# A change to a kernel

A Trainium2 kernel in Tile. Each change is traced through the code before it is run; then its result is given, and at the end why.

## The inputs

From the reference program:

~~~python
D_MODEL = 1024
BATCH = 1
SEQ = 2048
DEPTH = 2
DEC_BATCH = 8
DEC_SEQ = 16
PAST_LEN = 512
CHUNK = 64
N_MIXERS = 2
N_GDN = (DEPTH + 1) // 2
N_DIFF = DEPTH // 2
RMS_EPS = 1e-6
F32 = jnp.float32
GDN_HEADS = 8
GDN_DK = 128
GDN_DV = 128
GDN_QK_WIDTH = GDN_HEADS * GDN_DK
GDN_WIDTH = GDN_HEADS * GDN_DV
CONV_WIDTH = 4
GDN_CONV_CH = 2 * GDN_QK_WIDTH + GDN_WIDTH
GDN_IN = GDN_CONV_CH + GDN_WIDTH + 2 * GDN_HEADS
DIFF_HEADS = 8
DIFF_QK_DIM = 64
DIFF_V_DIM = 2 * DIFF_QK_DIM
DIFF_QK_WIDTH = DIFF_HEADS * 2 * DIFF_QK_DIM
DIFF_WIDTH = DIFF_HEADS * DIFF_V_DIM
DIFF_IN = 2 * DIFF_QK_WIDTH + 2 * DIFF_WIDTH
Q_BLOCK = 128
ROPE_THETA = 10000.0
kernel_name = "hybrid_gdn_diffattn_stream_step"
_drawn_inputs = setup_inputs
def setup_inputs(seed: int = 0) -> dict:
    key = jax.random.key(seed)
    ks = iter(jax.random.split(key, 32))
    def nrm(shape, s=1.0):
        return jax.random.normal(next(ks), shape, F32) * s
    def unif(shape, lo, hi):
        return jax.random.uniform(next(ks), shape, F32, lo, hi)
    dt = jnp.exp(unif((N_GDN, GDN_HEADS), math.log(1e-3), math.log(1e-1)))
    return {
        "x_prompt": nrm((BATCH, SEQ, D_MODEL)),
        "x_sample": nrm((DEC_BATCH, DEC_SEQ, D_MODEL)),
        "c_prompt": nrm((BATCH, D_MODEL)),
        "c_sample": nrm((DEC_BATCH, D_MODEL)),
        "state_gdn": nrm((N_GDN, DEC_BATCH, GDN_HEADS, GDN_DK, GDN_DV), 0.1),
        "cache_conv": nrm((N_GDN, DEC_BATCH, CONV_WIDTH - 1, GDN_CONV_CH)),
        "cache_k": nrm((N_DIFF, DEC_BATCH, PAST_LEN, DIFF_HEADS, 2 * DIFF_QK_DIM)),
        "cache_v": nrm((N_DIFF, DEC_BATCH, PAST_LEN, DIFF_HEADS, DIFF_V_DIM)),
        "norm_pre": 1.0 + nrm((DEPTH, D_MODEL), 0.02),
        "norm_post": 1.0 + nrm((DEPTH, D_MODEL), 0.02),
        "w_ada": nrm((DEPTH, D_MODEL, 3 * D_MODEL), 0.5 * D_MODEL ** -0.5),
        "b_ada": nrm((DEPTH, 3 * D_MODEL), 0.02),
        "w_in_gdn": nrm((N_GDN, D_MODEL, GDN_IN), D_MODEL ** -0.5),
        "conv_gdn": nrm((N_GDN, CONV_WIDTH, GDN_CONV_CH), CONV_WIDTH ** -0.5),
        "a_log_gdn": jnp.log(unif((N_GDN, GDN_HEADS), 1.0, 16.0)),
        "dt_bias_gdn": dt + jnp.log(-jnp.expm1(-dt)),
        "onorm_gdn": 1.0 + nrm((N_GDN, GDN_DV), 0.02),
        "w_out_gdn": nrm((N_GDN, GDN_WIDTH, D_MODEL), GDN_WIDTH ** -0.5),
        "w_in_diff": nrm((N_DIFF, D_MODEL, DIFF_IN), D_MODEL ** -0.5),
        "lam_q1": nrm((N_DIFF, DIFF_QK_DIM), 0.1),
        "lam_k1": nrm((N_DIFF, DIFF_QK_DIM), 0.1),
        "lam_q2": nrm((N_DIFF, DIFF_QK_DIM), 0.1),
        "lam_k2": nrm((N_DIFF, DIFF_QK_DIM), 0.1),
        "subln_diff": 1.0 + nrm((N_DIFF, DIFF_V_DIM), 0.02),
        "w_out_diff": nrm((N_DIFF, DIFF_WIDTH, D_MODEL), DIFF_WIDTH ** -0.5),
    }
def setup_inputs(seed=0):
    import zlib
    import numpy as np
    out = dict(_drawn_inputs(seed))
    spreads = {}
    factors = {'norm_post': 6.86,
     'onorm_gdn': 8.0,
     'lam_q1': 8.0,
     'lam_k1': 8.0,
     'lam_q2': 6.655,
     'lam_k2': 8.0,
     'subln_diff': 8.0}
    for name, (base, spread) in spreads.items():
        noise = np.random.default_rng([zlib.crc32(name.encode()), seed]).standard_normal(out[name].shape)
        drawn = base * np.exp(spread * noise) if base else spread * noise
        out[name] = jnp.asarray(drawn.astype(out[name].dtype))
    for name, factor in factors.items():
        out[name] = (out[name] * factor).astype(out[name].dtype)
    return out
~~~

## The kernel

This version passes the check below. Parts that the changes do not touch are left out, as marked.

~~~python
import math
from contextlib import ExitStack
import numpy as np
import concourse.bacc as bacc
import concourse.bass as bass
import concourse.tile as tile
from concourse import mybir
from concourse._compat import with_exitstack
from concourse.bass_utils import run_bass_kernel_spmd
F32 = mybir.dt.float32
F32R = mybir.dt.float32r
U32 = mybir.dt.uint32
# ... lines 13 to 15 left out
PSUM = bass.MemoryType.PSUM
DRAM = bass.MemoryType.DRAM
P = 128
# ... lines 19 to 30 left out
def _layout():
    off = 0
    for name, n in (("ident", 128), ("bmask", 8), ("eo", 2), ("sum4", 16), ("utri", 128), ("utri16", 128), ("blk16", 128),
                    ("lev", 64 * len(LEVELS)), ("half", 128), ("neg", 128), ("neg16", 128),
# ... lines 35 to 39 left out
def _constants():
# ... lines 41 to 56 left out
    for i, m in enumerate(LEVELS):
# ... lines 58 to 63 left out
    put("half", hm)
# ... lines 65 to 69 left out
def _rope_tables(seq):
    half = 32
    inv = np.float32(1.0) / (10000.0 ** (np.arange(half) / half)).astype(np.float32)
# ... lines 73 to 77 left out
class Weave:
# ... lines 79 to 93 left out
    def __init__(self, tc, kept):
# ... lines 95 to 103 left out
        self.places = {}
# ... lines 105 to 194 left out
    def spawn(self, gen, prio=0.0):
        t = dict(gen=gen, at=0.0, by=None, eng="pe", wait=None, take=None, prio=-prio, n=self.n)
        if self.cur:
            t["at"], t["by"] = self.cur["at"], self.cur["by"]
        self.n += 1
        self.streams.append(t)
    def phase(self):
        self.ev = {k: t for k, t in self.ev.items() if k[0] == "w"}
        self.places = {k: p for k, p in self.places.items() if k == (id(self.kept), "wz") or k[:2] in ("wq", "hT")}
    def done(self, key):
        self.ev[key] = self.cur["at"], self.cur["by"]
# ... lines 206 to 208 left out
    def tile(self, pool, shape, dtype, tag, bufs, eng="pe"):
        places = self.places.setdefault((id(pool), tag), [(0.0, None)] * bufs)
        k = yield Weave._Take(places, eng, range(bufs))
        t = pool.tile(shape, dtype, name=f"{tag}{k}", bufs=1)
        self.held[id(t)] = ([(places, k)], t)
        return t
    def hold(self, tiles, tag, eng="pe", among=None, span=1):
        places = self.places.setdefault(tag, [(0.0, None)] * len(tiles))
        k = yield Weave._Take(places, eng, among or range(len(tiles)))
        for i in range(1, span):
            yield Weave._Take(places, eng, (k + i,))
        self.held[id(tiles[k])] = ([(places, k + i) for i in range(span)], tiles[k])
        return tiles[k]
    def keep(self, tag, make, eng="pe"):
        places = self.places.setdefault(tag, [(0.0, None)])
        yield Weave._Take(places, eng, (0,))
        t = make()
        self.held[id(t)] = ([(places, 0)], t)
        return t
    def free(self, *tiles):
        for t in tiles:
            t = getattr(t, "t", t)
            for places, k in self.held.pop(id(t))[0]:
                assert places[k] is None
                places[k] = self.cur["at"], self.cur["by"]
    class _Take:
        def __init__(self, places, eng, among):
            self.places, self.eng, self.among = places, eng, among
        def free(self):
            return [k for k in self.among if self.places[k] is not None]
    def run(self):
        while self.streams:
            best, bk = None, None
            for t in self.streams:
# ... lines 243 to 247 left out
                if t["take"] is not None:
# ... lines 249 to 251 left out
                    r = max(r, min(self.when(t["take"].places[k], t["eng"]) for k in free))
# ... lines 253 to 262 left out
            if t["take"] is not None:
                p = t["take"].places
# ... lines 265 to 286 left out
def body(ctx, tc, I, O):
# ... lines 288 to 298 left out
    HALVES = [groups_of(first), groups_of(second)]
    where = {t: (gi, i) for half in HALVES for gi, ts in enumerate(half) for i, t in enumerate(ts)}
# ... lines 301 to 308 left out
    psB = ctx.enter_context(tc.tile_pool(name="psB", bufs=2, space=PSUM))
    turn = dict(A=0, B=0, st=0)
    W = Weave(tc, wpool)
    v, s, g, sy, pe = W.v, W.s, W.g, W.sy, W.pe
# ... lines 313 to 334 left out
    W.parts[wq.tensor.name] = 2 * KT * P
# ... lines 336 to 351 left out
    def bankB():
        turn["B"] ^= 1
        return psB.tile([P, 512], F32, name=f"bB{turn['B']}", bufs=1)
# ... lines 355 to 427 left out
    def vectors_in(ap):
# ... lines 429 to 437 left out
        for i, nm in enumerate(("lam_q1", "lam_k1", "lam_q2", "lam_k2")):
# ... lines 439 to 457 left out
    def load(key, w, ranges, kind):
# ... lines 459 to 465 left out
        def part(k, st, src):
# ... lines 467 to 477 left out
            if left[0] == 0:
                W.done(key)
# ... lines 480 to 490 left out
    def ada_load(key, l, f, hh, pool=None):
# ... lines 492 to 494 left out
        for k4 in range(0, KT, 4):
# ... lines 496 to 501 left out
            W.done(key + (k4,))
# ... lines 503 to 514 left out
    def ada_end(l, f, hh, bank, pa):
# ... lines 516 to 534 left out
        W.done(("w", "A", l, f, hh))
# ... lines 536 to 545 left out
    def hT_of(half, gi, eng="s"):
        n = len(HALVES[half][gi]) * P
        own = gi == len(HALVES[half]) - 1
        pool = tails[half] if own else hpool
        return (yield from W.keep(f"hT{gi}" + (f"_{half}" if own else ""), lambda: pool.tile(
# ... lines 551 to 565 left out
    def h_parts(l, half, gi, xs, pool):
        left = dict(x=KT, h=KT)
        hT = hTs[l, half, gi] = yield from hT_of(half, gi)
        for kt in range(KT):
            W.spawn(h_part(l, half, gi, kt, xs, hT, pool, left), 2)
    def h_part(l, half, gi, kt, xs, hT, pool, left):
        tiles = HALVES[half][gi]
# ... lines 573 to 576 left out
        ps = yield from W.tile(psB, [P, 512], F32, "bB", 2)
# ... lines 578 to 588 left out
        getattr(W, e).tensor_tensor(out=hT[:, 1, kt, 0:n], in0=ht[:, 0:n], in1=hT[:, 0, kt, 0:n].bitcast(F32),
                                    op=ALU.subtract)
        W.free(ht)
        left["h"] -= 1
        if left["h"] == 0:
            W.done(("w", "h", l, half, gi))
# ... lines 595 to 609 left out
            v.tensor_tensor(out=h3, in0=p3, in1=adaA[:, l, kt, 1:9, None].broadcast_to([P, NB, DS]), op=ALU.mult)
            v.tensor_tensor(out=h3, in0=h3, in1=adaB[:, l, kt, 1:9, None].broadcast_to([P, NB, DS]), op=ALU.add)
    def tok(hT, i):
        return lambda kt: (hT[:, 0, kt, i * P:(i + 1) * P], hT[:, 1, kt, i * P:(i + 1) * P])
    def out_loads(l, hi_):
        w = I[("w_out_gdn", "w_out_diff")[l]][0]
        return [(("w", "out", l, hi_, i), w, [(i * 256, 256)], k)
                for i, k in enumerate((("wide", 0, 2), (0, 2, "wide"))[l])]
    def start(half, pool, nx):
        xs = {}
        def rows(gi, t, left):
            yield from scale_rows(xs[t], pool)
            left.remove(t)
            if not left:
                yield from h_parts(0, half, gi, xs, pool)
        for gi, tiles in enumerate(HALVES[half]):
            left = set(tiles)
            for t in tiles:
                x = xs[t] = yield from W.tile(pool, [P, D], F32, "xn", nx, "sy")
                sy.dma_start(x, x_rows[t])
                W.spawn(rows(gi, t, left), 3)
    def first_start(pool):
        W.phase()
        todo = [("w", "ada", 0, f, hh) for hh in range(2) for f in (1, 0)]
        def ada():
            for i, x in enumerate(todo):
                yield from ada_load(x, *x[2:], pool)
                if i == 0:
                    W.spawn(start(0, pool, 8), 3)
        def apply():
            for x in todo:
                yield from ada_apply(x, *x[2:], lambda: W.tile(psA, [P, 512], F32, "bA", 2))
        W.spawn(ada(), 2)
        W.spawn(apply(), 3)
        def loads():
            yield (todo[-1] + (4,),)
            yield from load_all(gdn_loads(0)[:4])
        W.spawn(loads(), 0)
        W.run()
        W.ordered = False
    def turn_over(l, half, t, c0, n, o, z, bank, left):
        gi, i = where[t]
        gT = gTs[l, half, gi]
        dst = (slice(c0 // P, (c0 + n) // P), slice(i * P, (i + 1) * P))
        sy.dma_start(o[:, 0:n], og[l][t][:, c0:c0 + n])
        if z is not None:
            sy.dma_start(z[:, 0:n], zg[l][t][:, c0:c0 + n])
            e = W.either(n)
            yield e
            getattr(W, e).tensor_tensor(out=o[:, 0:n], in0=o[:, 0:n], in1=z[:, 0:n], op=ALU.mult)
            W.free(z)
        ps = yield from bank()
        for k in range(n // P):
            pe.transpose(ps[:, k * P:(k + 1) * P], o[:, k * P:(k + 1) * P], ident)
        W.free(o)
        p3 = ps[:, 0:n].rearrange("p (k c) -> p k c", c=P)
        yield "s"
        s.copy(gT[:, 0, dst[0], dst[1]], p3)
        yield "v"
        v.tensor_tensor(out=gT[:, 1, dst[0], dst[1]], in0=p3, in1=gT[:, 0, dst[0], dst[1]].bitcast(F32),
                        op=ALU.subtract)
        W.free(ps)
# ... lines 672 to 682 stand in the diff
                    z = None
                    if zg[l][t] is not None:
                        z = yield from places[1]()
                    W.spawn(turn_over(l, half, t, c0, min(step, D - c0), o, z, bank, left), 2)
    def out_proj(l, hi_, groups, pool, psO, ahead):
        W.phase()
# ... lines 689 to 694 stand in the diff
        banks = [bankA(), bankA()] + [psO.tile([P, 512], F32, name=f"bO{i}", bufs=1) for i in range(4)]
        cr = pool.tile([P, D], F32, name="crow", bufs=1)
        cs = pool.tile([P, D], F32, name="crows", bufs=1) if S_T in alltiles else None
        def new(shape, tag, bufs, eng):
            return W.tile(pool, shape, F32, tag, bufs, eng)
        def loads():
            yield from load_all(out_loads(l, hi_))
            yield from load(wkey(3), I[("w_out_gdn", "w_out_diff")[l]][0], [(768, 256)],
                            Wide(pool.tile([P, 2, KT, 256], F32R, name="wx", bufs=1)))
            yield from load_all(ahead)
        def projections():
            for t in alltiles:
                gi, i = where[t]
                yield ("w", "gT", l, t),
                gT = gTs[l, hi_, gi]
                halves = []
                for hh in range(2):
                    ps = yield from W.hold(banks, "A")
                    halves.append(ps)
                    for i2 in range(2):
                        key = wkey(2 * hh + i2)
                        yield (key,)
                        yield from mm3s(ps[:, i2 * 256:i2 * 256 + 256], tok(gT, i), slots[key].cols(0, 256))
                        if t == alltiles[-1] and 2 * hh + i2 < 3:
                            W.free(slots[key])
                        yield 0
                if t == groups[gi][-1]:
                    W.free(gT)
                W.spawn(residual(t, halves), 1)
                yield 0
        def residual(t, halves):
            gi = where[t][0]
            x = xs[t] = yield from new([P, D], "x", 3 if more else 5, "sy")
            sy.dma_start(x, x_rows[t] if l == 0 else x1d[t])
            ss = tiny.tile([P, 2], F32, name="ss2", bufs=4)
            for hh in range(2):
                yield "s"
                jk = pool.tile([P, 512], F32, name="jk", bufs=1)
                s.activation(out=jk, in_=halves[hh], func=AF.Square, accum_out=ss[:, hh:hh + 1])
            yield "v"
            sst = tiny.tile([P, 1], F32, name="sst")
            v.tensor_tensor(out=sst, in0=ss[:, 0:1], in1=ss[:, 1:2], op=ALU.add)
            yield "g"
            r = tiny.tile([P, 1], F32, name="rs")
            g.tensor_scalar(r, sst, 1.0 / D, EPS, op0=ALU.mult, op1=ALU.add)
            g.tensor_tensor(out=r, in0=r, in1=cpow[:, 0:1], op=ALU.pow)
# ... lines 741 to 747 stand in the diff
                yield e
                getattr(W, e).tensor_tensor(out=x[:, c], in0=x[:, c], in1=ro, op=ALU.add)
                W.free(ro)
            sy.dma_start(x1d[t] if l == 0 else y_rows[t], x)
            if l > 0:
                W.free(x)
                return
            yield from scale_rows(x, pool)
            left[gi] -= 1
            if left[gi] == 0:
                yield from h_parts(1, hi_, gi, xs, pool)
        def gates_in():
            yield "sy"
            sy.dma_start(cr, crow[l, 0:1].broadcast_to([P, D]))
            if cs is not None:
                for b in range(NB):
                    yield "sy"
# ... lines 765 to 770 stand in the diff
        W.run()
    def gdn_loads(hi_):
        return [(("w", "gdn", hi_, typ, h), w_gdn, [(typ * 1024 + h * P, P)], "narrow")
                for h in range(H) for typ in (1, 0, 2)]
    def mm3s(out, a, b, step=1):
        for kt in range(KT):
            ah, al = a(kt)
            bh, bl = b(kt)
            pe.matmul(out, ah, bh, start=kt == 0, stop=False)
            pe.matmul(out, ah, bl, start=False, stop=False)
            pe.matmul(out, al, bh, start=False, stop=kt == KT - 1)
            if kt % step == step - 1 and kt < KT - 1:
                yield 0
    def gdn_heads(hi_, tiles_of, pool, psC, psD, ahead):
        last = hi_ == len(HALVES) - 1
        NX, NWF, NE, NV, NK, NN = ((2, 2, 5, 1, 4, 4), (3, 2, 5, 1, 5, 5))[hi_]
        W.phase()
        NGr = len(tiles_of)
        first_tt = [sum(len(t) for t in tiles_of[:i]) for i in range(NGr)]
        banks = [bankB(), bankB()] + [p.tile([P, 512], F32, name=f"b{i}", bufs=1) for p in (psC, psD) for i in range(2)]
        def bank(eng="pe"):
            return W.hold(banks, "banks", eng)
        def new(shape, tag, bufs, eng):
            return W.tile(pool, shape, F32, tag, bufs, eng)
        if hi_ == 0:
            v.memset(tailsP, 0.0)
        U, gates = {}, {}
        h_in = [hTs[0, hi_, gi] for gi in range(NGr)]
        uses = [2] * NGr
        rows_left = {t: H + 4 for ts in tiles_of for t in ts}
        def used_h(gi):
            uses[gi] -= 1
            if uses[gi] == 0:
                W.free(h_in[gi])
# ... lines 805 to 811 stand in the diff
        for Y in Ys:
            g.memset(Y, 0.0)
        if hi_ == 0:
            for _, a in areas:
                for i in range(3):
                    sy.dma_start(a[2 * i:2 * i + 2, 0:4096].rearrange("t (p c) -> t p c", c=64),
                                      Ys[0].rearrange("p t c -> p (t c)")[:, 0:64])
        extras = [("w", "z", hi_, blk) for blk in range(4)]
        if hi_ == 0:
            extras[1:1] = [("w", "ada", 0, 2, hh) for hh in range(2)] + \
                [("w", "ada", 1, f, hh) for f in range(3) for hh in range(2)]
        def loads():
            yield from load_all(gdn_loads(hi_) + ahead[1:])
        def other_loads():
            for x in extras:
                if x[1] == "ada":
                    yield from ada_load(x, *x[2:])
                else:
                    yield from load(x, w_gdn, [(3072 + x[3] * WN, WN)], "wide")
            yield from load_all(ahead[:1])
        def others():
            for x in extras:
                if x[1] == "ada":
                    yield from ada_apply(x, *x[2:], bank)
                    continue
                yield (x,)
                for gi, tiles in enumerate(tiles_of):
                    for i, t in enumerate(tiles):
                        ps = yield from bank()
                        yield from mm3s(ps[:, 0:WN], tok(h_in[gi], i), slots[x].cols(0, WN))
                        W.spawn(gate_out(t, x[3], ps))
                        yield 0
                    if x == extras[-1]:
                        used_h(gi)
                W.free(slots[x])
        def projections():
            for h in range(H):
                for gi, tiles in enumerate(tiles_of):
                    n = len(tiles) * P
                    yield ("w", "h", 0, hi_, gi),
                    d = U[h, gi] = dict(left=len(tiles))
                    for typ in (1, 0, 2):
                        key = "w", "gdn", hi_, typ, h
                        yield (key,)
                        ps = yield from W.tile(psA, [P, 512], F32, "bA", 2)
                        yield from mm3s(ps[:, 0:n], slots[key].cols(0, P),
                                        lambda kt: (h_in[gi][:, 0, kt, 0:n], h_in[gi][:, 1, kt, 0:n]))
                        if gi == NGr - 1:
                            W.free(slots[key])
                        W.spawn(conv(h, gi, typ, ps, d), 1)
                        W.spawn((queries, keys, values)[typ](h, gi, d), 2)
                        yield 0
                    if h == H - 1:
                        used_h(gi)
        def cached():
            for c8 in range(0, 24, KT):
                t = yield from new([P, NB, P], "S0", 1, "sy")
                rows = t.rearrange("p b e -> p (b e)")[0:24]
                sy.dma_start(rows, I["cache_conv"][0].rearrange("b j c -> (b j) c")[:, c8 * P:(c8 + KT) * P])
                yield "pe"
                ps = yield from bank()
                for i in range(KT):
                    pe.transpose(ps[:, i * 24:(i + 1) * 24], rows[:, i * P:(i + 1) * P], ident[0:24, 0:24])
# ... lines 875 to 878 left out
            W.done(("cc",))
        def gate_columns():
            ab = pool.tile([P, MAXT, 2 * H], F32, name="ab", bufs=1)
            for gi, tiles in enumerate(tiles_of):
# ... lines 883 to 905 left out
        def gate_values(ab):
            alltiles = [t for ts in tiles_of for t in ts]
# ... lines 908 to 971 left out
            if sp < nt:
# ... lines 973 to 982 left out
                for i, src in enumerate((eG, neG)):
# ... lines 984 to 986 left out
            W.done(("gates",))
# ... lines 988 to 994 left out
        def conv(h, gi, typ, ps, d):
            tiles = tiles_of[gi]
# ... lines 997 to 1002 left out
            d[nm] = yield from new([P, 384], nm, NV if typ == 2 else NK, "s")
# ... lines 1004 to 1017 left out
            W.done(("tail", h, gi, typ))
# ... lines 1019 to 1039 left out
            W.done(("conv", h, gi, typ))
# ... lines 1041 to 1050 left out
        def keys(h, gi, d):
            tiles = tiles_of[gi]
# ... lines 1053 to 1062 left out
            W.done(("sq", h, gi))
            kd = d["kd"] = yield from new([P, 384], "kd", NK, "s")
# ... lines 1065 to 1081 left out
            W.done(("hn", h, gi))
# ... lines 1083 to 1086 left out
            W.done(("kd", h, gi))
        def decay(h, gi, d):
            tiles = tiles_of[gi]
# ... lines 1090 to 1099 left out
            W.done(("E", h, gi))
        def values(h, gi, d):
            nt = len(tiles_of[gi])
# ... lines 1103 to 1112 left out
            W.done(("nv", h, gi))
        def queries(h, gi, d):
            nt = len(tiles_of[gi])
# ... lines 1116 to 1127 left out
            W.done(("qk", h, gi))
# ... lines 1129 to 1136 left out
        def blocks(area, nl):
# ... lines 1138 to 1159 left out
            for m in (4, 8):
                def corner(a, s_, r, c):
                    return at(a, s_ * 2 * m * 17 + r * m * 16 + c * m, (16, m), (1, m))
                def product(A, B, out):
                    for i in range(8 // m):
                        v.tensor_tensor(out=at(T, i * m ** 3, (m * m, m), (m, m), (1, m)),
                                        in0=A[i][:, :, None, :].broadcast_to([nl, m, m, m]),
                                        in1=B[i].rearrange("p k c -> p c k")[:, None].broadcast_to([nl, m, m, m]),
# ... lines 1168 to 1178 left out
        def inverse(h, gi, d):
            nt = len(tiles_of[gi])
# ... lines 1181 to 1186 left out
            W.done(("xq", h, gi))
# ... lines 1188 to 1190 left out
            for e, r in enumerate((h0, h1)):
# ... lines 1192 to 1194 left out
            for e, r in enumerate((h0, h1)):
# ... lines 1196 to 1223 left out
            g.tensor_tensor(out=Wf[:, 0:nt].rearrange("p t (a c) -> p t a c", c=64),
                            in0=Wt[:, 0:nt, None, :].broadcast_to([P, nt, 2, 64]),
                            in1=C("half").rearrange("p (a c) -> p a c", c=64)[:, None].broadcast_to([P, nt, 2, 64]),
# ... lines 1227 to 1243 left out
            W.done(("inv", h, gi))
# ... lines 1245 to 1249 left out
        def scans():
            for h in range(H):
# ... lines 1252 to 1255 left out
                for gi, tiles in enumerate(tiles_of):
# ... lines 1257 to 1260 left out
                    for i, t in enumerate(tiles):
# ... lines 1262 to 1315 left out
        def normalize(h, gi, i, d, o):
# ... lines 1317 to 1326 left out
            sy.dma_start(og[0][tiles_of[gi][i]][:, h * P:(h + 1) * P], o)
            W.free(o)
            row_done(tiles_of[gi][i])
            d["norm"] -= 1
            if d["norm"] == 0:
                W.free(d["sm"])
        def scan_sample(h, gi, i, d):
            kd, nv = d["kd"], d["nv"]
            Q, Wf = d["E"][:, i], d["Wf"][:, i]
            c = slice(i * P, (i + 1) * P)
            kt_, qt_ = d["k"][:, c], d["q"][:, c]
            eo = gates["eo"]
            S0 = yield from new([P, NB, P], "S0", 1, "sy")
            sy.dma_start(S0, I["state_gdn"][0, :, h].rearrange("b k e -> k b e"))
            pc = yield from bank()
            for p_ in range(4):
                r = slice(32 * p_, 32 * p_ + 32)
                rhs = S0[:, 2 * p_:2 * p_ + 2, :].rearrange("p b e -> p (b e)")
                pe.matmul(pc[r, 0:256], kt_[:, r], rhs, start=True, stop=True)
            y = yield from new([P, P], "ys", 1, "v")
            for i2 in range(2):
                yield "v"
                v.scalar_tensor_tensor(out=y, in0=pc[:, i2 * P:(i2 + 1) * P], scalar=eo[:, 1, i2, h:h + 1],
                                       in1=nv[:, c] if i2 == 0 else y, op0=ALU.mult, op1=ALU.add)
            yield "pe"
            pe.matmul(pc[:, 256:384], Wf, y, start=True, stop=True)
            yield "v"
            r_ = y
            v.tensor_copy(r_, pc[:, 256:384])
            W.free(pc)
            po = yield from bank()
            for p_ in range(4):
                r = slice(32 * p_, 32 * p_ + 32)
                rhs = S0[:, 2 * p_:2 * p_ + 2, :].rearrange("p b e -> p (b e)")
                pe.matmul(po[r, 0:256], qt_[:, r], rhs, start=True, stop=True)
            pe.matmul(po[:, 256:384], Q, r_, start=True, stop=True)
            o = yield from new([P, P], "o", 3, "s")
            s.activation(out=o, in_=po[:, 256:384], func=AF.Copy, scale=-1.0)
            for i2 in range(2):
                yield "v"
                v.scalar_tensor_tensor(out=o, in0=po[:, i2 * P:(i2 + 1) * P], scalar=eo[:, 0, i2, h:h + 1],
                                       in1=o, op0=ALU.mult, op1=ALU.add)
            W.free(po)
            for pp in range(4):
                yield "g"
                rb = pool.tile([P, 2, P], F32, name="rb", bufs=1)
                g.tensor_tensor(out=rb, in0=r_[:, None, :].broadcast_to([P, 2, P]),
                                in1=C("bmask")[:, 2 * pp:2 * pp + 2, None].broadcast_to([P, 2, P]), op=ALU.mult)
                pd = yield from bank()
                pe.matmul(pd[:, 0:256], kd[:, c], rb.rearrange("p b e -> p (b e)"), start=True, stop=True)
                for b2 in range(2):
                    yield "v"
                    b = 2 * pp + b2
                    v.scalar_tensor_tensor(out=S0[:, b, :], in0=S0[:, b, :], scalar=gates["eGlS"][:, b, h:h + 1],
                                           in1=pd[:, b2 * P:(b2 + 1) * P], op0=ALU.mult, op1=ALU.add)
                W.free(pd)
            used(h, gi, i)
            W.free(y)
            sy.dma_start(O["state_gdn_sample"][0, :, h].rearrange("b k e -> k b e"), S0)
            W.free(S0)
            yield from normalize(h, gi, i, d, o)
        W.spawn(gate_columns(), 8)
        if hi_ == 0:
            W.spawn(cached(), 4)
        W.spawn(loads(), 6)
        W.spawn(other_loads(), 5.5)
# ... lines 1393 to 1399 stand in the diff
        if hi_ == 0:
            outs.append((24, cc, O["conv_sample"][0].rearrange("b j c -> (b j) c")))
        if hi_ == len(HALVES) - 1:
            outs.append((3, tailsP, O["conv_prompt"][0, 0]))
        for n, src, dst in outs:
            for c4 in range(6):
                ps = yield from bank()
                for i in range(4):
                    pe.transpose(ps[0:n, i * P:(i + 1) * P], src[:, c4 * 4 + i, :], ident)
                st = yield from W.tile(stg, [P, 2 * WN], F32, "st", 2, "v")
                v.tensor_copy(st[0:n, 0:512], ps[0:n, :])
                W.free(ps)
                sy.dma_start(dst[:, c4 * 512:(c4 + 1) * 512], st[0:n, 0:512])
                W.free(st)
                yield 0
    def diff_loads(hi_):
        kinds = ("wide", 0, 2)
        return [(("w", "diff", hi_, i, h), w_diff, [(c + h * P, P) for c in ((1024, 0), (2048, 3072))[i]],
                 kinds[(2 * h + i) % 3]) for h in range(H) for i in range(2)]
    def diff_heads(hi_, tiles_of, pool, psC, psD, ahead):
        alltiles = [t for ts in tiles_of for t in ts]
        prompt = [t for t in alltiles if t != S_T]
        pairs_of = [prompt[a:a + 2] for a in range(0, len(prompt), 2)]
        if S_T in alltiles:
            pairs_of.insert(1, [S_T])
        t0 = alltiles[0]
        last = hi_ == len(HALVES) - 1
        NKB, NPB, NSB = (5, 11, 0) if last else (3, 6, 6)
        W.phase()
        rows_left = {t: 3 * H if t == S_T else H for t in alltiles}
# ... lines 1430 to 1436 stand in the diff
        def new(shape, tag, bufs, eng, dtype=F32):
            return W.tile(pool, shape, dtype, tag, bufs, eng)
        if hi_ == 0:
            constants(pool, "comb", "comb")
        tb = pool.tile([P, MAXT, 64], F32, name="ropet", bufs=1)
        runs = [0] + [i for i in range(1, len(alltiles)) if alltiles[i] != alltiles[i - 1] + 1] + [len(alltiles)]
        for a, b in zip(runs, runs[1:]):
            rows = I["rope"][alltiles[a] * P:(alltiles[a] + b - a) * P, :]
            sy.dma_start(tb[:, a:b, :], rows.rearrange("(t p) c -> p t c", p=P))
        kp, vp, U = {}, {}, {}
        def loads():
            yield from load_all(diff_loads(hi_) + ahead)
        def past(h):
            for j in range(t0 // 4):
                kp[h, j] = yield from new([P, 2, 512], "kst", NKB, "g", F32R)
                g.dma_start(kp[h, j], kst_d[h][:, :, j * 512:(j + 1) * 512])
                vp[h, j] = yield from new([P, 4, P], "vpc", NKB, "sy")
                sy.dma_start(vp[h, j], v_d[h][4 * j:4 * j + 4].rearrange("j p e -> p j e"))
            W.done(("past", h))
        def projections():
            for h in range(H):
                if t0:
                    W.spawn(past(h), 4)
                for pair in pairs_of:
                    for kind, what in enumerate((rotate, drain)):
                        key = "w", "diff", hi_, kind, h
                        yield (key,)
                        ps = yield from W.tile(psA, [P, 512], F32, "bA", 2)
                        for k, t in enumerate(pair):
                            gi, i = where[t]
                            if h == 0:
                                yield ("w", "h", 1, hi_, gi),
                            yield from mm3s(ps[:, 256 * k:256 * k + 256], tok(hTs[1, hi_, gi], i),
                                            slots[key].cols(0, 256))
                            if t == alltiles[-1]:
                                W.free(slots[key])
                            if h == H - 1 and kind == 1 and t == tiles_of[gi][-1]:
                                W.free(hTs[1, hi_, gi])
                            if k == len(pair) - 1:
                                W.spawn(what(h, pair, ps), 1)
                            yield 0
        def rotate(h, pair, ps):
            t, n = pair[0], len(pair)
            i0 = alltiles.index(t)
            def heads(a):
                return a.rearrange("p t (a c) -> p t a c", c=32)[:, 0:n]
            r1 = yield from new([P, 2, 256], "r1", 2, "v")
            r2 = yield from new([P, 2, 256], "r2", 1, "v")
            p4, r14, r24 = heads(ps.rearrange("p (t c) -> p t c", c=256)), heads(r1), heads(r2)
            v.tensor_tensor(out=r14, in0=p4, in1=tb[:, i0:i0 + n, None, 0:32].broadcast_to([P, n, 8, 32]),
                            op=ALU.mult)
            for hf in range(2):
                v.tensor_tensor(out=r24[:, :, hf::2], in0=p4[:, :, 1 - hf::2],
                                in1=tb[:, i0:i0 + n, None, 32:64].broadcast_to([P, n, 4, 32]), op=ALU.mult)
            W.free(ps)
            yield "g"
            for hf in range(2):
                g.tensor_tensor(out=r14[:, :, hf::2], in0=r14[:, :, hf::2], in1=r24[:, :, hf::2],
                                op=ALU.add if hf else ALU.subtract)
            W.free(r2)
            if t == S_T:
                sy.dma_start(k_rows[t][:, h, :], r1[:, 0, 0:P])
# ... lines 1499 to 1503 left out
            if off == 0:
                kp[h, j] = yield from new([P, 2, 512], "kst", NKB, "s", F32R)
                W.done(("kpiece", h, j))
# ... lines 1507 to 1514 left out
            pk = yield from bank("B")
# ... lines 1516 to 1526 left out
            W.done(("k", h, t))
        def queries(h, pair, r1):
            for k, t in enumerate(pair):
# ... lines 1530 to 1536 left out
                pq = yield from bank("B")
# ... lines 1538 to 1546 left out
                W.done(("q", h, t))
        def rows_of(name, t, n, h):
            return O[name][0, 0, t * P:(t + n) * P, h, :].rearrange("(t p) d -> p t d", p=P)
        def drain(h, pair, ps):
# ... lines 1551 to 1555 left out
            else:
                if off == 0:
                    vp[h, j] = yield from new([P, 4, P], "vpc", NKB, "s")
                    W.done(("vpiece", h, j))
# ... lines 1560 to 1585 left out
            for x in pair:
                W.done(("v", h, x))
        def scores():
            for h in range(H):
                if t0:
                    yield ("past", h),
                for t in prompt:
# ... lines 1593 to 1600 left out
                    for j in range(npc):
                        w = min(512, nk - 512 * j)
                        for m in range(2):
                            p = d["p", m, j] = yield from new([P, 512], "p", NPB, "pe")
# ... lines 1605 to 1614 left out
        def expo(h, t, j, m, w, ps, p, d):
# ... lines 1616 to 1624 left out
            if d["left"] == 0:
                W.done(("exp", h, t))
# ... lines 1627 to 1657 left out
        def join(h, t, j, w, p1, p2, fj, end):
# ... lines 1659 to 1664 left out
            W.done(("a", h, t, j))
        def flip(h, t, d):
            for j in range(d["n"]):
# ... lines 1668 to 1670 left out
                pt = yield from bank("B")
# ... lines 1672 to 1681 left out
                W.done(("at", h, t, j))
# ... lines 1683 to 1724 left out
        def attend_sample(h, rot):
            pq = yield from bank("B")
# ... lines 1727 to 1739 left out
            def keys(gb, b4, e):
# ... lines 1741 to 1744 left out
                pt = yield from bank("B")
# ... lines 1746 to 1755 left out
                W.done(("kT", h, gb, b4))
            for gb in range(2):
# ... lines 1758 to 1769 left out
                    pe.matmul(ps[r, :], lq, e["kT", b4].rearrange("p j d -> p (j d)"), start=True, stop=True)
                    pe.matmul(ps2[r, 0:DS], lq, kTo[:, b * DS:(b + 1) * DS], start=True, stop=True)
                    W.free(e["kT", b4])
                yield "v"
                nm = pool.tile([P, 2], F32, name="snm", bufs=2)
                v.reduce_max(out=nm[:, 0:1], in_=ps, axis=AX.X, negate=True)
                v.reduce_max(out=nm[:, 1:2], in_=ps2[:, 0:DS], axis=AX.X, negate=True)
                nmm = pool.tile([P, 1], F32, name="snmm", bufs=2)
                v.tensor_tensor(out=nmm, in0=nm[:, 0:1], in1=nm[:, 1:2], op=ALU.min)
                zs = pool.tile([P, 2], F32, name="szs", bufs=2)
                p = yield from new([P, 4, P], "sp", NSB, "s")
                pf = p.rearrange("p j d -> p (j d)")
                p2 = pool.tile([P, DS], F32, name="p2s", bufs=1)
                s.activation(out=pf, in_=ps, func=AF.Exp, bias=nmm, accum_out=zs[:, 0:1])
                s.activation(out=p2, in_=ps2[:, 0:DS], func=AF.Exp, bias=nmm, accum_out=zs[:, 1:2])
                W.free(ps, ps2)
                yield "v"
                rz = pool.tile([P, 1], F32, name="srz", bufs=2)
                v.tensor_tensor(out=rz, in0=zs[:, 0:1], in1=zs[:, 1:2], op=ALU.add)
                v.reciprocal(rz, rz)
                v.tensor_tensor(out=rz, in0=rz, in1=combs, op=ALU.mult)
                cm = pool.tile([P, P], F32, name="cm", bufs=1)
                v.tensor_scalar(cm, C("comb"), rz, None, op0=ALU.mult)
                pa = yield from bank("B")
                for j in range(4):
                    pe.matmul(pa[:, j * P:(j + 1) * P], p[:, j, :], cm, start=True, stop=True)
                yield "v"
                at = p.rearrange("p j d -> p (j d)")
                v.tensor_copy(at, pa)
                W.free(pa)
                pa2 = yield from bank("B")
                pe.matmul(pa2[0:DS, 0:P], p2, cm, start=True, stop=True)
                yield "s"
                at2 = pool.tile([DS, P], F32, name="at2", bufs=1)
                s.copy(at2, pa2[0:DS, 0:P])
                W.free(pa2)
                yield ("v", h, S_T), "sy"
                vown = yield from new([DS, 4, P], "vown", 1, "sy")
                sy.dma_start(vown, vs_d[h].rearrange("(b q) e -> q b e", q=DS)[:, 4 * gb:4 * gb + 4])
                vrs = {}
                def rows(b4):
                    vr = yield from new([P, 4, P], "sp", NSB, "sy")
                    sy.dma_start(vr, I["cache_v"][0, 4 * gb + b4, :, h, :].rearrange("(j p) d -> p j d", p=P))
                    vrs[b4] = vr
                    W.done(("vr", h, gb, b4))
                for b4 in range(4):
                    W.spawn(rows(b4), 2)
                po = None
                for b4 in range(4):
                    yield ("vr", h, gb, b4),
                    if po is None:
                        po = yield from bank("D")
                    r = slice(32 * b4, 32 * b4 + 32)
                    for j in range(4):
                        pe.matmul(po[r, 0:P], at[:, j * P + 32 * b4:j * P + 32 * b4 + 32], vrs[b4][:, j, :],
                                  start=j == 0, stop=False)
                    pe.matmul(po[r, 0:P], at2[:, 32 * b4:32 * b4 + 32], vown[:, b4, :], start=False, stop=True)
                    W.free(vrs[b4])
                W.free(p, vown)
                W.spawn(finish(h, gb, po, None), 2)
                yield "pe"
            W.free(kTo, qbd)
        W.spawn(loads(), 7)
# ... lines 1833 to 1839 stand in the diff
                tc.tile_pool(name=f"l0d_{hi_}", bufs=2, space=PSUM, reuse_waits="tile") as psD, \
                tc.tile_pool(name=f"hd_{hi_}", bufs=2, reuse_waits="tile") as pool:
            gdn_heads(hi_, groups, pool, psC, psD, out_loads(0, hi_))
        with tc.tile_pool(name=f"o0_{hi_}", bufs=2, reuse_waits="tile") as pool, \
                tc.tile_pool(name=f"o0p_{hi_}", bufs=1, space=PSUM, reuse_waits="tile") as psO:
            out_proj(0, hi_, groups, pool, psO, diff_loads(hi_)[:3])
        with tc.tile_pool(name=f"l1_{hi_}", bufs=2, reuse_waits="tile") as pool, \
                tc.tile_pool(name=f"l1c_{hi_}", bufs=3, space=PSUM, reuse_waits="tile") as psC, \
                tc.tile_pool(name=f"l1d_{hi_}", bufs=1, space=PSUM, reuse_waits="tile") as psD:
            diff_heads(hi_, groups, pool, psC, psD, out_loads(1, hi_))
        more = hi_ + 1 < len(HALVES)
        if more:
            tails[hi_ + 1] = ctx.enter_context(tc.tile_pool(name=f"h_{hi_ + 1}", bufs=1, side="right",
                                                            reuse_waits="tile"))
        with tc.tile_pool(name=f"o1_{hi_}", bufs=2, reuse_waits="tile") as pool, \
                tc.tile_pool(name=f"o1p_{hi_}", bufs=1, space=PSUM, reuse_waits="tile") as psO:
            out_proj(1, hi_, groups, pool, psO, gdn_loads(hi_ + 1)[:4] if more else [])
    with tc.tile_pool(name="h_0", bufs=1) as tails[0]:
        with tc.tile_pool(name="vecs", bufs=1) as ap, tc.tile_pool(name="vecps", bufs=2, space=PSUM) as aps:
            with tc.tile_pool(name="adap", bufs=1) as ap_:
                adaptation_input(ap_, aps)
            rest = vectors_in(ap)
            with tc.tile_pool(name="n0", bufs=2, reuse_waits="tile") as pool:
                first_start(pool)
            vectors(ap, aps, *rest)
        layers(0, HALVES[0])
    for hi_ in range(1, len(HALVES)):
        layers(hi_, HALVES[hi_])
_INS = ("x_prompt", "x_sample", "c_prompt", "c_sample", "state_gdn", "cache_conv", "cache_k", "cache_v",
        "norm_pre", "norm_post", "w_ada", "b_ada", "w_in_gdn", "conv_gdn", "a_log_gdn", "dt_bias_gdn",
        "onorm_gdn", "w_out_gdn", "w_in_diff", "lam_q1", "lam_k1", "lam_q2", "lam_k2", "subln_diff", "w_out_diff")
def _outs(seq):
    return (("y_prompt", (1, seq, D)), ("y_sample", (NB, DS, D)), ("state_gdn_prompt", (1, 1, H, P, P)),
            ("conv_prompt", (1, 1, 3, 3 * D)), ("k_prompt", (1, 1, seq, H, P)), ("v_prompt", (1, 1, seq, H, P)),
            ("state_gdn_sample", (1, NB, H, P, P)), ("conv_sample", (1, NB, 3, 3 * D)),
            ("k_sample", (1, NB, DS, H, P)), ("v_sample", (1, NB, DS, H, P)))
def kernel(**inputs):
    seq = inputs["x_prompt"].shape[1]
    arrays = {k: np.ascontiguousarray(np.asarray(inputs[k])) for k in _INS}
    arrays["consts"] = _constants()
    arrays["rope"] = _rope_tables(seq)
    outs = _outs(seq)
    nc = bacc.Bacc("TRN2", target_bir_lowering=False, num_devices=1)
    I = {k: nc.dram_tensor(f"in_{k}_dram", a.shape, F32, kind="ExternalInput").ap() for k, a in arrays.items()}
    O = {k: nc.dram_tensor(f"out_{i}_dram", sh, F32, kind="ExternalOutput").ap() for i, (k, sh) in enumerate(outs)}
    with tile.TileContext(nc) as tc:
        body(tc, I, O)
    res = run_bass_kernel_spmd(nc, [{f"in_{k}_dram": a for k, a in arrays.items()}], core_ids=[0])
    r = res.results[0]
    return tuple(r[f"out_{i}_dram"] for i in range(len(outs)))
~~~

## The check

Each version is built for the chip and then run in the instruction-level simulator with its race detector on. The run must end, and the outputs must be finite and agree with the reference within bounds. A version can fail by a data race, a semaphore race, a deadlock, NaN or inf, wrong values, a read of memory that it has not written, or a refusal by the build. The simulator fills memory that was never written with NaN and refuses most reads of bytes that still belong to an earlier tile. Tile gives a tile its slot at its first write; tiles of one tag take their slots in the order in which the code first writes them, while other ready work may be reordered; a deadlock over slots is found when the kernel is built. The race detector takes semaphore waits and drains, with what follows from them, as order. Queue order serves between TensorE's matmuls and transposes, except in the row-tile case below; on another engine it does not order a compute instruction's write after an earlier compute instruction's read, whatever the distance. It also counts as data races, when nothing orders them, two engines on one PSUM bank and 32-partition quadrant, reads included; two matmuls from different row tiles of one tiling mode into one bank and quadrant; and two Pool instructions in which different Q7 cores both read or both write the same 16 partitions, the cores being counted from each operand's start partition. A wait on an engine's compute instruction covers its earlier compute instructions. Most reads of SBUF or PSUM bytes last written under another tensor's name are refused, padding included.

## Change 1, to the kernel above

~~~diff
--- before.py
+++ after.py
@@ -672,11 +672,11 @@
         left[0] -= n
         if left[0] == 0:
             W.done(("w", "gT", l, t))
-    def collect(l, half, step, places, bank):
-        for gi, tiles in enumerate(HALVES[half]):
+    def collect(l, half, groups, step, places, bank):
+        for gi in groups:
             gTs[l, half, gi] = yield from hT_of(half, gi)
-            for t in tiles:
-                yield ("rows", t), "sy"
+            for t in HALVES[half][gi]:
+                yield ("w", "rows", l, t), "sy"
                 left = [D]
                 for c0 in range(0, D, step):
                     o = yield from places[0]()
@@ -689,6 +689,7 @@
         alltiles = [t for ts in groups for t in ts]
         left = {gi: len(ts) for gi, ts in enumerate(groups)}
         more = l == 1 and hi_ + 1 < len(HALVES)
+        NR = 2 if more else 5
         xs = {}
         def wkey(i):
             return "w", "out", l, hi_, i
@@ -741,7 +742,7 @@
             gate = cs if t == S_T else cr
             for hh in range(2):
                 c = slice(hh * 512, hh * 512 + 512)
-                ro = yield from new([P, 512], "ro", 2, "v")
+                ro = yield from new([P, 512], "ro", NR, "v")
                 v.scalar_tensor_tensor(out=ro, in0=halves[hh], scalar=r, in1=gate[:, c], op0=ALU.mult, op1=ALU.mult)
                 W.free(halves[hh])
                 e = W.either(512)
@@ -765,6 +766,8 @@
                     sy.dma_start(cs[b * DS:(b + 1) * DS], crow[l, b + 1:b + 2].broadcast_to([DS, D]))
         W.spawn(loads(), 7)
         W.spawn(gates_in(), 0)
+        W.spawn(collect(l, hi_, range(len(groups) - 1, len(groups)), 512, [lambda: new([P, 512], "ro", NR, "sy")] * 2,
+                        lambda: W.tile(psB, [P, 512], F32, "bB", 2)), 1)
         if more:
             W.spawn(start(hi_ + 1, pool, 3), 1)
         W.spawn(projections(), 0)
@@ -805,7 +808,7 @@
         def row_done(t):
             rows_left[t] -= 1
             if rows_left[t] == 0:
-                W.done(("rows", t))
+                W.done(("w", "rows", 0, t))
         constants(pool, "lev", "neg16")
         lev = C("lev").rearrange("p (l c) -> p l c", c=64)
         Ys = [pool.tile([P, 3, P], F32, name=f"Y{i}", bufs=1) for i in range(1 + hi_)]
@@ -1393,7 +1396,7 @@
         W.spawn(scans(), 5)
         W.spawn(projections(), 0)
         W.spawn(others(), -1)
-        W.spawn(collect(0, hi_, 384, [lambda: new([P, 384], "k", NK, "sy"), lambda: new([P, 384], "q", NK, "sy")], bank), 1)
+        W.spawn(collect(0, hi_, range(NGr - 1), 384, [lambda: new([P, 384], "k", NK, "sy"), lambda: new([P, 384], "q", NK, "sy")], bank), 1)
         W.run()
     def conv_outputs(hi_, bank):
         outs = []
@@ -1430,7 +1433,7 @@
         def row_done(t):
             rows_left[t] -= 1
             if rows_left[t] == 0:
-                W.done(("rows", t))
+                W.done(("w", "rows", 1, t))
         def bank(which, eng="pe"):
             p, n = dict(B=(psB, 2), C=(psC, 3), D=(psD, 1))[which]
             return W.tile(p, [P, 512], F32, "b" + which, n, eng)
@@ -1833,7 +1836,7 @@
         W.spawn(scores(), 3)
         W.spawn(projections(), 0)
         W.spawn(conv_outputs(hi_, lambda: bank("B")), -1)
-        W.spawn(collect(1, hi_, 512, [lambda: new([P, 512], "p", NPB, "sy")] * 2, lambda: bank("B")), 1)
+        W.spawn(collect(1, hi_, range(len(tiles_of) - 1), 512, [lambda: new([P, 512], "p", NPB, "sy")] * 2, lambda: bank("B")), 1)
         W.run()
     def layers(hi_, groups):
         with tc.tile_pool(name=f"l0c_{hi_}", bufs=2, space=PSUM, reuse_waits="tile") as psC, \
~~~

### Trace

1. The diff, hunk by hunk.
- `collect` gains a `groups` argument. It walks `HALVES[half][gi]` and waits on `("w", "rows", l, t)`.
- `out_proj` gains `NR = 2 if more else 5`.
- `residual` takes tag "ro" with NR slots of [P, 512] (2 KiB each) instead of 2.
- `out_proj` spawns `collect` for the last group only, step 512, with "ro" for both places and psB tag "bB", 2 banks.
- `row_done` in `gdn_heads` fires `("w", "rows", 0, t)`, and its `collect` covers `range(NGr - 1)` with step 384.
- `row_done` in `diff_heads` fires `("w", "rows", 1, t)`, and its `collect` covers `range(len(tiles_of) - 1)` with step 512.

2. Does the last group's row event survive into `out_proj`? `W.phase()` there rebuilds `self.ev` with `k[0] == "w"`. The new key starts with "w" and survives, where the old `("rows", t)` would have been dropped. Writer and waiter agree on shape: l is 0 from `gdn_heads`, 1 from `diff_heads`, and both collects pass the same l. `run` loops `while self.streams`, so every norm and gate stream ends before the phase does, and the events exist. A tile t belongs to one half, so (l, t) is fired once. The "gT" events of the earlier groups also start with "w" and survive.

3. Is each group collected exactly once? With three groups, for instance, the heads phase takes 0 and 1, and `out_proj` takes `range(2, 3)`, which is 2. `layers` passes `groups` equal to `HALVES[hi_]`, so `where[t]` and `HALVES[half][gi]` name the same tiles. `projections` in `out_proj` yields `("w", "gT", l, t)` before it looks up `gTs[l, hi_, gi]`. For the last group that lookup follows the assignment in `collect`, since "gT" fires only when `left[0]` reaches 0.

4. Is the storage of the last gT free at that time? `hT_of` uses `W.keep` with tag `hT{gi}_{half}`, and `phase` retains places whose `k[:2]` is "hT". At l = 0 the old h tile is freed by `used_h(gi)` after two uses, both in `gdn_heads`. At l = 1 `W.free(hTs[1, hi_, gi])` runs in `diff_heads`. Both phases have ended, so the place is not None. After the projections of the group's last tile, `W.free(gT)` returns it, and `h_parts(1, ...)` can take it only afterwards. With `more`, `start(hi_ + 1, ...)` takes the next half's tags: its own tail carries `_1`, while this group's carries `_0`. They do not meet.

5. Pieces of `turn_over` at step 512: c0 = 0 has n = 512, columns 0:4 of KT; c0 = 512 has n = 512, columns 4:8. `left` goes 1024, 512, 0. Four transposes fill one 2 KiB bank [P, 512]. `o[:, 0:n]` fits the [P, 512] "ro" tile. The first write of `o` is the DMA from `og[l][t]`, and of `z` the DMA from `zg[l][t]`, ahead of any read. The optional multiply is SBUF only, so either vector or Pool may run it. ScalarE reads the bank and writes half 0 of gT, then VectorE reads both; Tile orders these accesses. Every byte of the last gT for that tile is written before its event.

6. Can the "ro" slots lock with NR = 2? Where z exists, `collect` takes o, then waits for z. The other slot may belong to a `residual`. That residual, once it holds `ro`, only does the gated product, yields an engine, adds and frees it; it takes no second slot while holding one. Two residuals could hold both slots, and both free them. So z arrives, and `turn_over` is spawned with both slots. It frees z after the multiply, then needs one "bB" bank and frees o after the transposes. The next piece takes the pair again. With NR = 5, two pairs fit plus one more. The place list is created by `setdefault` with length NR from either caller, so slot counts agree.

7. Can the "bB" banks lock? `out_proj` builds `banks` from `bankA()` twice and four from psO; psB is used by `h_part` and now `turn_over`, both through `W.tile(psB, ..., "bB", 2)`, so one place list guards both. Banks: psA 2, psB 2, psO 4, total 8. `h_part` is spawned only after `hT_of` succeeded, so it never holds a bank while waiting for gT to go. Part of its body is left out, but what it is seen to need does not come from "ro".

8. A longer cycle: `projections` waits for the last gT, `collect` waits for "ro", residuals wait for x. At l = 0 there are 5 x slots, held until a group's `h_parts` end. Earlier residuals waiting for x hold A banks, not "ro". Their `h_parts` wait for `hT{gi}` of an earlier group, which `projections` frees before it reaches the last group. `start(hi_ + 1)` may hold its three "xn" tiles until an earlier `hT{gi}` is freed; `collect` needs none of those. No cycle.

9. Space. `ro` grows by 3 × 2 KiB = 6 KiB where `more` is false. Printed tags there: crow 4, crows 4 if S_T is present, wx 16, x 20, ro 10, jk 2, at most 56 KiB. With `more`: crow 4, crows 4 likewise, wx 16, x 12, xn 12, ro 4, jk 2, or 54 KiB, with the next half's tail pool open as well, at 64 bytes per token: 16 KiB for its two tiles. The passing `more` phase holds both tails; each grown phase holds one. The growth therefore sits below an already accepted peak, if crows falls in half 0, as the `hi_ == 0` handling of `cached` suggests. `_layout` and the other pools are left out, so no full total can be formed.

10. DRAM order: `og` and `zg` writes come from earlier phases and the reads now come later. Their allocation is left out, but they are indexed by layer and tile and outlive one heads pool, since `collect` is called generically. Tile inserts the completion waits between DMA write and DMA read; the Trainium skill's DMA page requires such a wait because queues do not order them. For the DRAM order, the moved read changes when it is issued.

11. Slot order: `W._Take` gives slot k only after the former holder's accesses are emitted, and each name `ro{k}` has `bufs=1`. Every wait thus points to an already emitted instruction, also on the in-order sync queue. New names `NR`, `NGr`, `tiles_of` and `new` are all bound before use.

12. Weighing: no fault stands. The riskiest new access is the read of the last group's rows in `out_proj`, closed by the `k[0] == "w"` filter together with the renamed `W.done` lines. The residual risks are space and the unseen scheduler lines. The forecast is that the version passes.

Verdict before the run: it passes the check (chance of passing: 88 in 100).

### Result

The version passed the check.

## Why change 1 passed

A near version produced NaN or inf:

~~~text
NonfiniteError: og1_0_96 has 16384 nan elements, 25%
~~~

From that version to this one:

~~~diff
--- before.py
+++ after.py
@@ -677,5 +677,5 @@
             gTs[l, half, gi] = yield from hT_of(half, gi)
             for t in HALVES[half][gi]:
-                yield ("w", "rows", t), "sy"
+                yield ("w", "rows", l, t), "sy"
                 left = [D]
                 for c0 in range(0, D, step):
@@ -809,5 +809,5 @@
             rows_left[t] -= 1
             if rows_left[t] == 0:
-                W.done(("w", "rows", t))
+                W.done(("w", "rows", 0, t))
         constants(pool, "lev", "neg16")
         lev = C("lev").rearrange("p (l c) -> p l c", c=64)
@@ -1434,5 +1434,5 @@
             rows_left[t] -= 1
             if rows_left[t] == 0:
-                W.done(("w", "rows", t))
+                W.done(("w", "rows", 1, t))
         def bank(which, eng="pe"):
             p, n = dict(B=(psB, 2), C=(psC, 3), D=(psD, 1))[which]
~~~

The easiest place to break was the lifetime of the row event. `out_proj` now collects the last group after `W.phase()`, which keeps only events with `k[0] == "w"`, so the key had to begin with "w". Such an event also outlives layer 0. What keeps layer 1 right is the `l` in `yield ("w", "rows", l, t), "sy"`, matched by `W.done(("w", "rows", 0, t))` and `W.done(("w", "rows", 1, t))`.

The near version differs only there. Its `("w", "rows", t)` was set in layer 0 and still present in `diff_heads`, so `collect` for the earlier groups did not wait for layer 1's rows. It still had to get its tile from `hT_of`, which `projections` frees only at `h == H - 1`; by then the scores of the last heads may still be running. `turn_over` then issues `sy.dma_start(o[:, 0:n], og[l][t][:, c0:c0 + n])` before their rows are written. Tile orders accesses as the code emits them, so a read emitted before its write gets no wait on it.

The message fits: `og1_0_96` is likely a layer 1 `og` tile. 16384 NaN at 25% means 65536 elements, a [128, 512] piece, and 16384 is 128 × 128, one head's columns. Likely the last head was missing. The filling of unwritten memory with NaN comes from the check.

On a chip. No chip run of this version is shown, and a pass in the simulator leaves that open.

The trace in hindsight. The forecast was right. Step 2 decided it, with steps 3 and 12: writer and waiter agree on `(l, t)`, each fired once. It did not ask what an event that outlives its layer would do without `l`, which is the risk the near version shows; its closing line covers it only implicitly. Step 9 leans on a guess ("if crows falls in half 0") with `_layout` and other pools left out; the build's acceptance settles the space. Step 8 and step 11 lean on left-out scheduler and `h_part` lines; the pass settles the deadlock doubts. Step 10 infers the lifetime of `og` and `zg` from an allocation not printed; the pass settles that for the simulator.

To carry over. When a completion key is renamed so that it survives a phase reset, check that it also names everything that repeats across phases, here the layer, or a later wait is met by the earlier layer's event.
